# A change to a kernel

A Trainium2 kernel in Tile. Each change is traced through the code before it is run; then its result is given, and at the end why.

## The inputs

From the reference program:

~~~python
D_MODEL = 1024
BATCH = 1
SEQ = 1024
DEPTH = 1
DEC_BATCH = 8
DEC_SEQ = 16
PAST_LEN = 1024
CHUNK = 64
Q_BLOCK = 128
N_HEADS = 4
HEAD_DIM = 64
V_DIM = 2 * HEAD_DIM
ATTN_WIDTH = N_HEADS * V_DIM
CONV_WIDTH = D_MODEL - ATTN_WIDTH
MIX_WIDTH = ATTN_WIDTH + CONV_WIDTH
CONV_K = 31
QK_COLS = N_HEADS * 2 * HEAD_DIM
IN_COLS = 2 * QK_COLS + ATTN_WIDTH + 2 * CONV_WIDTH
D_FF = 4 * D_MODEL
N_MEM = 256
MEM_HEADS = 4
MEM_HEAD_DIM = 128
MEM_WIDTH = MEM_HEADS * MEM_HEAD_DIM
N_BUCKETS = 32
MAX_DISTANCE = 128
EPS = 1e-6
NEG_INF = -1e30
kernel_name = 'hybrid_diffattn_conformer_stream_step'
_drawn_inputs = setup_inputs
def setup_inputs(seed: int = 0) -> dict:
    key = jax.random.key(seed)
    ks = jax.random.split(key, 40)
    def nrm(k, shape, scale):
        return jax.random.normal(k, shape, jnp.float32) * scale
    def gain(k, shape):
        return 1.0 + 0.05 * jax.random.normal(k, shape, jnp.float32)
    return {
        'x_prompt': nrm(ks[0], (BATCH, SEQ, D_MODEL), 1.0),
        'x_sample': nrm(ks[1], (DEC_BATCH, DEC_SEQ, D_MODEL), 1.0),
        'cache_k': nrm(ks[2], (DEPTH, DEC_BATCH, PAST_LEN, N_HEADS, 2, HEAD_DIM), 1.0),
        'cache_v': nrm(ks[3], (DEPTH, DEC_BATCH, PAST_LEN, N_HEADS, V_DIM), 1.0),
        'cache_conv': nrm(ks[4], (DEPTH, DEC_BATCH, CONV_K - 1, CONV_WIDTH), 0.5),
        'cache_mem_k': nrm(ks[5], (DEPTH, DEC_BATCH, N_MEM, MEM_HEADS, MEM_HEAD_DIM), 1.0),
        'cache_mem_v': nrm(ks[6], (DEPTH, DEC_BATCH, N_MEM, MEM_HEADS, MEM_HEAD_DIM), 1.0),
        'mem_prompt': nrm(ks[7], (BATCH, N_MEM, D_MODEL), 1.0),
        'rel_table': nrm(ks[8], (N_BUCKETS, N_HEADS), 0.5),
        'g_mix': gain(ks[9], (DEPTH, D_MODEL)),
        'w_in': nrm(ks[10], (DEPTH, D_MODEL, IN_COLS), D_MODEL ** -0.5),
        'g_q': gain(ks[11], (DEPTH, HEAD_DIM)),
        'g_k': gain(ks[12], (DEPTH, HEAD_DIM)),
        'lam_vec': nrm(ks[13], (DEPTH, 4, HEAD_DIM), 0.1),
        'g_sub': gain(ks[14], (DEPTH, V_DIM)),
        'w_conv': nrm(ks[15], (DEPTH, CONV_K, CONV_WIDTH), CONV_K ** -0.5),
        'b_conv': nrm(ks[16], (DEPTH, CONV_WIDTH), 0.02),
        'ln_g': gain(ks[17], (DEPTH, CONV_WIDTH)),
        'ln_b': nrm(ks[18], (DEPTH, CONV_WIDTH), 0.02),
        'w_out': nrm(ks[19], (DEPTH, MIX_WIDTH, D_MODEL), MIX_WIDTH ** -0.5),
        'g_cross': gain(ks[20], (DEPTH, D_MODEL)),
        'g_mem': gain(ks[21], (DEPTH, D_MODEL)),
        'w_mq': nrm(ks[22], (DEPTH, D_MODEL, MEM_WIDTH), D_MODEL ** -0.5),
        'w_mk': nrm(ks[23], (DEPTH, D_MODEL, MEM_WIDTH), D_MODEL ** -0.5),
        'w_mv': nrm(ks[24], (DEPTH, D_MODEL, MEM_WIDTH), D_MODEL ** -0.5),
        'g_mq': gain(ks[25], (DEPTH, MEM_HEAD_DIM)),
        'g_mk': gain(ks[26], (DEPTH, MEM_HEAD_DIM)),
        'w_mo': nrm(ks[27], (DEPTH, MEM_WIDTH, D_MODEL), MEM_WIDTH ** -0.5),
        'g_ffn': gain(ks[28], (DEPTH, D_MODEL)),
        'w_ff1': nrm(ks[29], (DEPTH, D_MODEL, D_FF), D_MODEL ** -0.5),
        'w_ff2': nrm(ks[30], (DEPTH, D_FF, D_MODEL), D_FF ** -0.5),
    }
def setup_inputs(seed=0):
    import zlib
    import numpy as np
    out = dict(_drawn_inputs(seed))
    spreads = {}
    factors = {'lam_vec': 7.027, 'b_conv': 3.875, 'ln_b': 7.834, 'g_cross': 8.0, 'g_mq': 8.0}
    for name, (base, spread) in spreads.items():
        noise = np.random.default_rng([zlib.crc32(name.encode()), seed]).standard_normal(out[name].shape)
        drawn = base * np.exp(spread * noise) if base else spread * noise
        out[name] = __import__('jax').numpy.asarray(drawn.astype(out[name].dtype))
    for name, factor in factors.items():
        out[name] = (out[name] * factor).astype(out[name].dtype)
    return out
~~~

## The kernel

This version passes the check below. Parts that the changes do not touch are left out, as marked.

~~~python
import math
from contextlib import ExitStack
import concourse.bass as bass
import concourse.tile as tile
from concourse import mybir
from concourse.masks import make_identity
from concourse._compat import with_exitstack
F32 = mybir.dt.float32
R32 = mybir.dt.float32r
AF = mybir.ActivationFunctionType
ALU = mybir.AluOpType
AX = mybir.AxisListType
PSUM = bass.MemoryType.PSUM
DRAM = bass.MemoryType.DRAM
P = 128
D = 1024
KT = D // P
NT = 9
NH = 4
EPS = 1e-6
LAM_INIT = 0.8 - 0.6 * math.exp(0.0)
BIG = 1e30
BUCKETS = [
# ... lines 24 to 29 left out
FAR = 15
NDIAG = 383
WB, RB = 9, 6
def f32(ap):
    return ap.bitcast(F32)
@with_exitstack
def kernel_body(
    ctx: ExitStack, tc: tile.TileContext,
    x_prompt, x_sample, cache_k, cache_v, cache_conv, cache_mem_k, cache_mem_v, mem_prompt,
    rel_table, g_mix, w_in, g_q, g_k, lam_vec, g_sub, w_conv, b_conv, ln_g, ln_b, w_out,
    g_cross, g_mem, w_mq, w_mk, w_mv, g_mq, g_mk, w_mo, g_ffn, w_ff1, w_ff2,
    y_prompt, y_sample, k_prompt, v_prompt, conv_prompt, mem_k_prompt, mem_v_prompt,
    k_sample, v_sample, conv_sample,
):
    nc = tc.nc
    act, dve, pool, pe, sp = nc.scalar, nc.vector, nc.gpsimd, nc.tensor, nc.sync
# ... lines 46 to 53 left out
    cst = ctx.enter_context(tc.tile_pool(name="cst", bufs=1))
    dram = ctx.enter_context(tc.tile_pool(name="dram", bufs=1, space=DRAM))
    wpool = ctx.enter_context(tc.tile_pool(name="wpool", bufs=WB))
    rpool = ctx.enter_context(tc.tile_pool(name="rpool", bufs=RB))
    small = ctx.enter_context(tc.tile_pool(name="small", bufs=4))
    def sm(w, tag, bufs=None):
        return small.tile([P, w], F32, name=tag, tag=tag, bufs=bufs)
    nsplit, every = [0], [3]
    def load_w(dst_srcs, n, name):
        u = wpool.tile([P, 2, 512], R32, name=name, tag="w")
        raw = rpool.tile([P, 512], F32, name=name + "r", tag="r")
        for dst, src in dst_srcs:
            sp.dma_start(dst(raw), src)
        act.copy(u[:, 0, :n], raw[:, :n])
        nsplit[0] += 1
        eng = pool if nsplit[0] % every[0] else dve
        eng.tensor_sub(u[:, 1, :n], raw[:, :n], f32(u[:, 0, :n]))
        return u
    def load_w_plain(src, n, name):
        return load_w([(lambda u: u[:, :n], src)], n, name)
    def mm3(out, lh, ll, rh, rl, first, last):
        pe.matmul(out, lh, rh, start=first, stop=False)
        pe.matmul(out, lh, rl, start=False, stop=False)
        pe.matmul(out, ll, rh, start=False, stop=last)
    def split(dst_h, dst_l, ps, scale=None):
        if scale is None:
            act.copy(dst_h, ps)
            dve.tensor_sub(dst_l, ps, f32(dst_h))
        else:
            act.activation(dst_h, ps, AF.Copy, scale=scale)
            dve.scalar_tensor_tensor(out=dst_l, in0=ps, scalar=scale, in1=f32(dst_h),
                                     op0=ALU.mult, op1=ALU.subtract)
    def rpow(out, ms, n):
        pool.tensor_tensor(out, ms, neghalf[:, :n], op=ALU.pow)
    def tok(a, k, t, hl):
        g, c = divmod(t, 3)
        return a[g][k // 4][:, hl, k % 4, c * P:(c + 1) * P]
    ident = cst.tile([P, P], F32, name="ident")
    make_identity(nc, ident)
    neghalf = cst.tile([P, 8], F32, name="neghalf")
    pool.memset(neghalf, -0.5)
    zero = cst.tile([P, 1], F32, name="zero")
    pool.memset(zero, 0.0)
    p1 = ExitStack()
    hp_ = p1.enter_context(tc.tile_pool(name="hp", bufs=6, reuse_waits="tile"))
    wk = p1.enter_context(tc.tile_pool(name="wk1", bufs=2, reuse_waits="tile"))
    pps = p1.enter_context(tc.tile_pool(name="pps1", bufs=8, space=PSUM, reuse_waits="tile"))
    pca, pcv = ExitStack(), ExitStack()
    cva = pca.enter_context(tc.tile_pool(name="cva", bufs=1, side="right", reuse_waits="tile"))
    cv = pcv.enter_context(tc.tile_pool(name="cv", bufs=4, side="right", reuse_waits="tile"))
    pin = {"p": pps}
    def bank(name):
        return pin["p"].tile([P, 512], F32, name=name, tag="ps")
    def load_x(t):
        xt = wk.tile([P, D], F32, name=f"x_{t}", tag="big", bufs=3)
        sp.dma_start(xt, xf[t])
        return xt
    xs = [load_x(t) for t in range(3)]
    NROW = 48
    NC_ = {}
    rows = cv.tile([NROW, P], F32, name="rows", bufs=1)
    r0 = 0
    for nm, src, n in (("g_mix", g_mix, 8), ("g_cross", g_cross, 8), ("g_mem", g_mem, 8),
                       ("g_ffn", g_ffn, 8), ("b_conv", b_conv, 4), ("ln_g", ln_g, 4),
                       ("ln_b", ln_b, 4), ("g_sub", g_sub, 1), ("g_mq", g_mq, 1)):
# ... lines 119 to 121 left out
    for nm, src in (("g_q", g_q), ("g_k", g_k)):
# ... lines 123 to 126 left out
    cols = cst.tile([P, NROW], F32, name="cols")
    ps0 = bank("ps0")
    pe.transpose(ps0[:, :r0], rows[:r0], ident[:r0, :r0])
    dve.tensor_copy(cols[:, :r0], ps0[:, :r0])
    def col(nm, k=0):
        j = NC_[nm] + k
        return cols[:, j:j + 1]
    hT = [[None, None] for _ in range(3)]
    def norm_transpose(g):
        for j in range(3):
            t = 3 * g + j
            xt = xs[t]
            scr = rpool.tile([P, 512], F32, name=f"xs_{t}", tag="r")
# ... lines 140 to 147 left out
        for half in range(2):
            hT[g][half] = hp_.tile([P, 2, 4, 384], R32, name=f"h{g}_{half}", tag="hT")
# ... lines 150 to 157 left out
    def load_wz(ct):
        wz = []
        for kk in range(4):
            dst = []
            for j in range(2):
                k = 2 * kk + j
                src = w_in[0, k * P:(k + 1) * P, 1536:2560].rearrange("p (s c) -> p s c", s=2)[:, :, ct * P:(ct + 1) * P]
                dst.append((lambda u, j=j: u[:, j * 256:(j + 1) * 256].rearrange("p (s c) -> p s c", s=2), src))
            wz.append(load_w(dst, 512, f"wz{ct}_{kk}"))
        return wz
    acc = cva.tile([P, 4, 1152], F32, name="acc", bufs=1)
    cpb, csb = [], []
    for ct in range(4):
        cp = cv.tile([P, 1054], F32, name=f"cp{ct}", tag="cp")
        cs = cv.tile([P, 8, 46], F32, name=f"cs{ct}", tag="cs")
# ... lines 173 to 175 left out
    def glu(ct, wz, g):
# ... lines 177 to 183 left out
        sg = wk.tile([P, 384], F32, name=f"sg{ct}_{g}", tag="sg")
# ... lines 185 to 190 left out
    def history(ct):
        hist = cv.tile([120, 2, P], F32, name=f"hist{ct}", tag="hist", bufs=1)
        for j in range(2):
            sp.dma_start(hist[:, j, :], cache_conv[0, 4 * j:4 * j + 4, :, ct * P:(ct + 1) * P].rearrange("b t c -> (b t) c"))
        ps = bank(f"hi{ct}")
        for j in range(2):
            pe.transpose(ps[:, j * 120:(j + 1) * 120], hist[:, j, :], ident[:120, :120])
        dve.tensor_copy(csb[ct][:, :, 0:30], ps[:, :240].rearrange("p (b t) -> p b t", t=30))
# ... lines 199 to 204 left out
    wcrow = cv.tile([31, 512], F32, name="wcrow", bufs=1)
# ... lines 206 to 209 left out
    wc = cst.tile([P, 4, 31], F32, name="wc")
    dve.tensor_copy(wc, ps0[:, :128].rearrange("p (c j) -> p c j", j=32)[:, :, :31])
    history(0)
    gsub = cst.tile([P, 1], F32, name="gsub")
    dve.tensor_scalar_mul(gsub, col("g_sub"), 1.0 - LAM_INIT)
    gq = cst.tile([P, 1], F32, name="gq")
    dve.tensor_scalar_mul(gq, col("g_q"), -0.125)
    gqk = cst.tile([P, 1], F32, name="gqk")
    dve.tensor_mul(gqk, gq, col("g_k"))
    gmkb = cst.tile([P, P], F32, name="gmkb")
    sp.dma_start(gmkb, g_mk[0].partition_broadcast(P))
    lamb = wk.tile([P, 512], F32, name="lamb", tag="zn", bufs=4)[:, :256].rearrange("p (a d) -> p a d", a=4)
    sp.dma_start(lamb.rearrange("p a d -> p (a d)"),
                 lam_vec[0].rearrange("a d -> (a d)").partition_broadcast(P))
    lamp = wk.tile([P, 512], F32, name="lamp", tag="zn", bufs=4)[:, :128].rearrange("p (a d) -> p a d", a=2)
# ... lines 225 to 228 left out
    neglam = cst.tile([P, 1], F32, name="neglam")
    dve.tensor_sub(neglam, lams[:, 1:2], lams[:, 0:1])
    dve.tensor_scalar_add(neglam, neglam, -LAM_INIT)
    tabT = wk.tile([P, 512], F32, name="tabT", tag="zn", bufs=4)[:NH, :32]
    sp.dma_start(tabT, rel_table.rearrange("b h -> h b"))
    diag = wk.tile([P, 512], F32, name="diag", tag="zn", bufs=4)[:NH, :NDIAG]
# ... lines 235 to 238 left out
    ddiag = dram.tile([NH, NDIAG], F32, name="ddiag")
    sp.dma_start(ddiag, diag)
    brev = wk.tile([P, NH, 256], F32, name="brev", tag="big", bufs=3)
# ... lines 242 to 244 left out
    flip = wk.tile([P, 512], F32, name="flip", tag="zn", bufs=4)[:, :P]
# ... lines 246 to 248 left out
    bias = wk.tile([P, NH, 256], F32, name="bias", tag="big", bufs=3)
    dbias = dram.tile([16, NH, 256], F32, name="dbias")
    dbm = dram.tile([P, NH, 256], F32, name="dbm")
# ... lines 252 to 259 left out
    selc = cst.tile([P, 64], F32, name="selc")
    lamcol = cst.tile([P, 1], F32, name="lamcol")
    selo = cst.tile([P, NH, 16], F32, name="selo")
    pool.memset(selo, 0.0)
    for h in range(NH):
        for half in range(2):
# ... lines 266 to 274 left out
    mrow = wk.tile([P, 512], F32, name="mrow", tag="zn", bufs=4)[:, :64].rearrange("p (h q) -> p h q", h=NH)
# ... lines 276 to 287 left out
    gkb = cst.tile([P, 64], F32, name="gkb")
    sp.dma_start(gkb, g_k[0].partition_broadcast(P))
    dq = [dram.tile([NT * P, D], F32, name="dq0"), dram.tile([NT * P, D], F32, name="dq1")]
    dv = dram.tile([NT * P, 512], F32, name="dv")
    for wi in range(3):
        wu = [load_w_plain(w_in[0, k * P:(k + 1) * P, wi * 512:(wi + 1) * 512], 512, f"wqkv{wi}_{k}") for k in range(KT)]
        for t in range(NT):
# ... lines 295 to 297 left out
            zn = wk.tile([P, 512], F32, name=f"zn{wi}_{t}", tag="zn", bufs=4)
# ... lines 299 to 303 left out
            sq = wk.tile([P, 512], F32, name=f"sq{wi}_{t}", tag="sq")
# ... lines 305 to 312 left out
            zd = wk.tile([P, 8, 2, 64], F32, name=f"zd{wi}_{t}", tag="big", bufs=3)
            act.copy(zd, zn.rearrange("p (a d) -> p a d", a=8).unsqueeze(2).broadcast_to([P, 8, 2, 64]))
            sp.dma_start(dq[wi][t * P:(t + 1) * P, :], zd.rearrange("p a b d -> p (a b d)"))
            if wi == 1:
                ko = wk.tile([P, 512], F32, name=f"ko{t}", tag="sq")
# ... lines 318 to 320 left out
    for ct in range(4):
        cp, cs = cpb[ct], csb[ct]
        ps = bank(f"st{ct}")
        pe.transpose(ps[:30, 0:P], cp[:, 1024:1054], ident)
        for j in range(2):
            cst_ = cv.tile([P, 4, 30], F32, name=f"cst{ct}_{j}", tag="cst", bufs=2)
            pool.tensor_copy(cst_, cs[:, 4 * j:4 * j + 4, 16:46])
            pe.transpose(ps[:120, (1 + j) * P:(2 + j) * P], cst_.rearrange("p b t -> p (b t)"), ident)
        convp = cv.tile([30, P], F32, name=f"convp{ct}", tag="convp", bufs=1)
        convs = cv.tile([120, 2, P], F32, name=f"convs{ct}", tag="convs", bufs=1)
# ... lines 331 to 352 left out
    pps = p2.enter_context(tc.tile_pool(name="pps2", bufs=1, space=PSUM, reuse_waits="tile"))
    wk = p2.enter_context(tc.tile_pool(name="wkA", bufs=2, reuse_waits="tile"))
    mix = dram.tile([NT * P, 512], F32, name="mix")
    dcv = dram.tile([3, P, 4, 384], F32, name="dcv")
    PB = {"sc": 2, "tr": 1, "kT": 2, "ss": 2, "acc": 1}
    def bk(tag, name):
        return pps.tile([P, 512], F32, name=name, tag=tag, bufs=PB[tag])
    def conv_norm():
        for g in range(3):
            xn = []
            for t in range(3 * g, 3 * g + 3):
# ... lines 364 to 374 left out
                x_ = wl.tile([P, 512], F32, name=f"xn{t}", tag="xn", bufs=4)
# ... lines 376 to 378 left out
            zt = wl.tile([P, 4, 384], F32, name=f"zt{g}", tag="zt", bufs=2)
            for ct in range(4):
# ... lines 381 to 383 left out
                sg = wl.tile([P, 384], F32, name=f"sl{g}_{ct}", tag="sl", bufs=2)
# ... lines 385 to 390 left out
    def load_bias(h):
        b = wk.tile([P, 512], F32, name=f"biasm{h}", tag="biasm")
        pool.memset(b[:, 0:256], 0.0)
        sp.dma_start(b[:, 256:512], dbm[:, h, :])
        biasm[h] = b
    def load_half(wi, h, c):
        r = wk.tile([P, 4, 2, 2, 64], F32, name=f"r{wi}_{h}_{c}", tag="rq", bufs=3)
        sp.dma_start(r.rearrange("p t m b d -> p t (m b d)"),
                     dq[wi][c * 512:(c + 1) * 512, h * 256:(h + 1) * 256].rearrange("(t p) c -> p t c", p=P))
        return r
    def prep_keys(h, kS, c):
        kr = load_half(1, h, c)
# ... lines 403 to 413 left out
    def prep_values(h, c):
        vr = wk.tile([P, 4, P], F32, name=f"vr{h}_{c}", tag="rv")
        sp.dma_start(vr, dv[c * 512:(c + 1) * 512, h * P:(h + 1) * P].rearrange("(t p) e -> p t e", p=P))
        vt = wk.tile([P, 4, 2, P], R32, name=f"vt{h}_{c}", tag="vt", bufs=3)
        act.copy(vt[:, :, 0, :], vr)
        pool.tensor_sub(vt[:, :, 1, :], vr, f32(vt[:, :, 0, :]))
        return vt
    def prep_queries(h, pr, qr):
        ps = bk("tr", f"qst{h}_{pr}")
        for j in range(2):
            for m in range(2):
                pe.transpose(ps[:, (2 * j + m) * P:(2 * j + m + 1) * P],
                             qr[:, 2 * (pr % 2) + j, m].rearrange("p b d -> p (b d)"), ident)
        qs = wk.tile([P, 2, 2, 2, P], R32, name=f"qs{h}_{pr}", tag="qs")
        split(qs[:, 0].rearrange("p j m q -> p (j m q)"), qs[:, 1].rearrange("p j m q -> p (j m q)"), ps, gqk)
        return qs
    def attend(h, i, qs, kS, s0):
# ... lines 431 to 434 left out
        for m in range(2):
# ... lines 436 to 451 left out
            pm = wk.tile([P, 1024], F32, name=f"p{h}_{i}_{m}", tag=f"p{m}", bufs=2 - m)
# ... lines 453 to 468 left out
    def weights_transposed(h, i, w, wT):
        for jb in range(i // 4 + 1):
            nj = min(4, i + 1 - 4 * jb)
            ps = bk("tr", f"pT{h}_{i}_{jb}")
            for j in range(nj):
                pe.transpose(ps[:, j * P:(j + 1) * P], w[:, (4 * jb + j) * P:(4 * jb + j + 1) * P], ident)
            split(wT[jb][:, 0, i % 2, :nj, :].rearrange("p j q -> p (j q)"),
                  wT[jb][:, 1, i % 2, :nj, :].rearrange("p j q -> p (j q)"), ps[:, :nj * P])
            yield
    def pair_values(h, pr, wT, vs, s0):
# ... lines 479 to 487 left out
        oT = wk.tile([P, 256], F32, name=f"oT{h}_{pr}", tag="oT")
        act.copy(oT, po[:, :256])
        pt = bk("acc", f"ot{h}_{pr}")
        for ii in range(2):
            pe.transpose(pt[:, ii * P:(ii + 1) * P], oT[:, ii * P:(ii + 1) * P], ident)
        ms = sm(2, "ms2")
        ot = wk.tile([P, 2, P], F32, name=f"o{h}_{pr}", tag="o")
# ... lines 495 to 506 left out
    def prompt_prep(h, pr):
        if pr == 0:
            load_bias(h)
            kSs[h] = wk.tile([P, 2, 1024], R32, name=f"kS{h}", tag="kS", bufs=1)
            vss[h] = []
        if pr % 2 == 0:
            yield from prep_keys(h, kSs[h], pr // 2)
            qrs[h] = load_half(0, h, pr // 2)
            vss[h].append(prep_values(h, pr // 2))
        qs = prep_queries(h, pr, qrs[h])
        yield
        return qs
    def prompt_tile(h, i, st):
        pr = i // 2
        if i % 2 == 0:
            st["qs"] = yield from prompt_prep(h, pr)
            st["s0", pr % 2] = sm(2, "s0")
        st["w", i % 2] = yield from attend(h, i, st["qs"], kSs[h], st["s0", pr % 2][:, i % 2:i % 2 + 1])
    def prompt_rest(h, i, st):
        pr = i // 2
        if i % 2 == 0:
            st["wT"] = [wk.tile([P, 2, 2, 4, P], R32, name=f"wT{h}_{pr}_{jb}", tag="wT") for jb in range((2 * pr + 1) // 4 + 1)]
        yield from weights_transposed(h, i, st["w", i % 2], st["wT"])
        if i % 2 == 1:
            yield from pair_values(h, pr, st["wT"], vss[h], st["s0", pr % 2])
    def alternate(a, b):
        live = [a, b]
        while live:
            for it in list(live):
                try:
                    next(it)
                except StopIteration:
                    live.remove(it)
                    continue
                yield
    def prompt_stream():
        st = {}
        prev = None
        for h in range(NH):
            for i in range(8):
                new = prompt_tile(h, i, st)
                if prev is None:
                    yield from new
                else:
                    yield from alternate(new, prev)
                prev = prompt_rest(h, i, st)
        yield from prev
    sx = {}
    def sample_setup():
        biass = ws.tile([P, 512], F32, name="biass", bufs=1)
        pool.memset(biass[:, 0:384], 0.0)
        biasn = ws.tile([P, 240], F32, name="biasn", bufs=1)
# ... lines 559 to 564 left out
        q8 = ws.tile([P, 2, NH, P], R32, name="q8", bufs=1)
        k8 = ws.tile([P, 2, NH, P], R32, name="k8", bufs=1)
        v8 = ws.tile([P, 2, NH, P], R32, name="v8", bufs=1)
        for dst, wi, gain in ((q8, 0, gq), (k8, 1, col("g_k"))):
            r = rpool.tile([P, NH, P], F32, name=f"n8_{wi}", tag="r")
# ... lines 570 to 576 left out
        r = rpool.tile([P, NH, P], F32, name="n8_2", tag="r")
# ... lines 578 to 581 left out
        for j in range(2):
            z = ws.tile([P, 2, 640], R32, name=f"bd{j}", bufs=1)
# ... lines 584 to 586 left out
    def sample_keys(b):
        q8, z = sx["q8"], sx["bd"][b % 2]
        for m in range(2):
            mr = slice(m * 64, m * 64 + 64)
            pool.tensor_copy(z[mr].rearrange("p l (h c) -> p l h c", c=160)[:, :, :, m * 16:m * 16 + 16],
                             f32(q8[mr, :, :, b * 16:(b + 1) * 16]))
        zh = [z[:, 0, h * P:(h + 1) * P] for h in range(NH)]
        zl = [z[:, 1, h * P:(h + 1) * P] for h in range(NH)]
        sc = sx["sc", b] = []
        for c in range(2):
            kr = ws.tile([P, 4, 512], F32, name=f"kr{b}_{c}", tag="kr")
            sp.dma_start(kr, cache_k[0, b, c * 512:(c + 1) * 512].rearrange("(t p) h m d -> p t (h m d)", p=P))
            sb = bk("ss", f"ss{b}_{c}")
            for h in range(NH):
                ps = bk("kT", f"kT{b}_{c}_{h}")
                for t in range(4):
                    pe.transpose(ps[:, t * P:(t + 1) * P], kr[:, t, h * P:(h + 1) * P], ident)
                u = wpool.tile([P, 2, 512], R32, name=f"ku{b}_{c}_{h}", tag="w")
                split(u[:, 0, :], u[:, 1, :], ps)
                mm3(sb, zh[h], zl[h], u[:, 0, :], u[:, 1, :], h == 0, h == NH - 1)
                yield
            sc.append(sb)
        sx["z", b] = (zh, zl)
    def sample_weights(b):
        biass, biasn, k8 = sx["biass"], sx["biasn"], sx["k8"]
        zh, zl = sx["z", b]
        sc = sx["sc", b]
# ... lines 614 to 625 left out
        pm = ws.tile([P, 1024], F32, name=f"sp{b}", tag="sp", bufs=1)
        pn = ws.tile([P, P], F32, name=f"sn{b}", tag="sn", bufs=1)
# ... lines 628 to 637 left out
        cm = ws.tile([P, 64], F32, name=f"cm{b}", tag="cm")
        dve.tensor_scalar_mul(cm, selc, r)
        wt = ws.tile([P, 9, 2, 64], R32, name=f"wt{b}", tag="wt", bufs=1)
        for src, t0, n in ((pm, 0, 8), (pn, 8, 1)):
# ... lines 642 to 647 left out
    def sample_values(b):
        wt, v8 = sx["wt", b], sx["v8"]
        po = bk("acc", f"spo{b}")
        for t in range(9):
            lw = wt[:, t].rearrange("p l q -> p (l q)")
            if t < 8:
                u = load_w_plain(cache_v[0, b, t * P:(t + 1) * P].rearrange("p h e -> p (h e)"), 512, f"vu{b}_{t}")
                vh, vl = u[:, 0, :], u[:, 1, :]
            else:
                vh, vl = (v8[:, hl].rearrange("p h e -> p (h e)") for hl in range(2))
            pe.matmul(po, lw, vh, start=t == 0, stop=False)
            pe.matmul(po, lw, vl, start=False, stop=t == 8)
            if t < 8:
                yield
        raw = ws.tile([P, 512], F32, name=f"raw{b}", tag="raw", bufs=1)
        act.copy(raw, po)
        ps = bk("acc", f"so{b}")
        for h in range(NH):
            pe.matmul(ps[:16, h * P:(h + 1) * P], selo[:, h, :], raw[:, h * P:(h + 1) * P], start=True, stop=True)
        o16 = ws.tile([16, 512], F32, name=f"o16_{b}", tag="o16", bufs=1)
        act.copy(o16, ps[:16, :])
        sp.dma_start(mix[8 * P + b * 16:8 * P + (b + 1) * 16, :], o16)
        yield
    def sample_stream():
        sample_setup()
        yield
        yield from sample_keys(0)
        for b in range(8):
            yield from sample_weights(b)
            if b < 7:
                yield from alternate(sample_keys(b + 1), sample_values(b))
            else:
                yield from sample_values(b)
    def weave(main, na, side, nb):
        live = [[main, na], [side, nb]]
        while live:
            for e in list(live):
                for _ in range(e[1]):
                    try:
                        next(e[0])
                    except StopIteration:
                        live.remove(e)
                        break
    every[0] = 1000
    ps_ = prompt_stream()
    wl = pcn.enter_context(tc.tile_pool(name="wkL", bufs=2, side="right", reuse_waits="tile"))
    cn = conv_norm()
    for _ in range(6):
        next(ps_)
    for _ in cn:
        next(ps_)
    pcn.close()
    pca.close()
    ws = p2.enter_context(tc.tile_pool(name="wkS", bufs=2, side="right", reuse_waits="tile"))
    weave(ps_, 1, sample_stream(), 1)
    p2.close()
    every[0] = 2
    mt = ctx.enter_context(tc.tile_pool(name="mt", bufs=3, reuse_waits="tile"))
    hc = ctx.enter_context(tc.tile_pool(name="hc", bufs=3, reuse_waits="tile"))
    xpool = ctx.enter_context(tc.tile_pool(name="xpool", bufs=9, reuse_waits="tile"))
    pc = ExitStack()
    wk = pc.enter_context(tc.tile_pool(name="wkC", bufs=2, reuse_waits="tile"))
    pps = pc.enter_context(tc.tile_pool(name="ppsC", bufs=1, space=PSUM, reuse_waits="tile"))
    PB.update({"mm": 2, "tr": 2, "sc": 2, "kT": 1, "sx": 1})
    GO = (2, 0, 1)
    def new_group(nm, g, half):
        return (mt if half else hc).tile([P, 2, 4, 384], R32, name=f"{nm}{g}_{half}", tag="hT")
    mkT = wk.tile([P, 2, NH, 256], R32, name="mkT", bufs=1)
    mvs = wk.tile([P, 2, 2, 512], R32, name="mvs", bufs=1)
    def half(name):
        return wk.tile([P, 512], F32, name=name, tag="half", bufs=4)
    def memory_stream():
        mm_ = []
        vm = []
        mem2 = hc.tile([P, 2, D], F32, name="mem2", tag="hT")
        for t in range(2):
            xt = mem2[:, t, :]
            sp.dma_start(xt, mem_prompt[0, t * P:(t + 1) * P, :])
            ms2 = sm(2, "msm2")
            for q in range(2):
                act.activation(half(f"mems{t}_{q}"), xt[:, q * 512:(q + 1) * 512], AF.Square, scale=1.0 / 32,
                               accum_out=ms2[:, q:q + 1])
            ms = sm(1, "msm")
            pool.tensor_scalar(ms, ms2[:, 0:1], ms2[:, 1:2], EPS, op0=ALU.add, op1=ALU.add)
            rs = sm(1, "rsm")
            rpow(rs, ms, 1)
            vm.append((ms, rs))
            mm_.append(xt)
        mh = [new_group("mem", h_, 0) for h_ in range(2)]
        for k in range(KT):
            ps = bk("tr", f"memT{k}")
            for t in range(2):
                pe.transpose(ps[:, t * P:(t + 1) * P], mm_[t][:, k * P:(k + 1) * P], ident)
            split(mh[k // 4][:, 0, k % 4, :256], mh[k // 4][:, 1, k % 4, :256], ps[:, :256], col("g_mem", k))
            yield
        for which, wsrc in (("k", w_mk), ("v", w_mv)):
            pst = [bk("mm", f"m{which}{t}") for t in range(2)]
            for k in range(KT):
                u = load_w_plain(wsrc[0, k * P:(k + 1) * P, :], 512, f"wm{which}{k}")
                a = mh[k // 4]
                for t in range(2):
                    mm3(pst[t], a[:, 0, k % 4, t * P:(t + 1) * P], a[:, 1, k % 4, t * P:(t + 1) * P],
                        u[:, 0, :], u[:, 1, :], k == 0, k == KT - 1)
                yield
            for t in range(2):
                ps = pst[t]
                mo = half(f"m{which}o{t}")
                if which == "k":
                    sq = half(f"mksq{t}")
                    act.activation(sq, ps, AF.Square, scale=1.0 / math.sqrt(P))
                    ms = sm(4, "ms4")
                    dve.tensor_reduce(out=ms, in_=sq.rearrange("p (h d) -> p h d", h=NH), axis=AX.X, op=ALU.add)
                    e = sm(1, "e1")
                    pool.tensor_scalar_mul(e, vm[t][0], EPS)
                    pool.tensor_scalar(ms, ms, e, None, op0=ALU.add)
                    rs = sm(4, "rs4")
                    rpow(rs, ms, 4)
                    for h in range(NH):
                        dve.scalar_tensor_tensor(out=mo[:, h * P:(h + 1) * P], in0=ps[:, h * P:(h + 1) * P],
                                                 scalar=rs[:, h:h + 1], in1=gmkb, op0=ALU.mult, op1=ALU.mult)
                    sp.dma_start(mem_k_prompt[0, 0, t * P:(t + 1) * P].rearrange("t h d -> t (h d)"), mo)
                    pt = bk("tr", f"mkt{t}")
                    for h in range(NH):
                        pe.transpose(pt[:, h * P:(h + 1) * P], mo[:, h * P:(h + 1) * P], ident)
                    split(mkT[:, 0, :, t * P:(t + 1) * P], mkT[:, 1, :, t * P:(t + 1) * P],
                          pt.rearrange("p (h k) -> p h k", h=NH))
                else:
                    act.activation(mo, ps, AF.Copy, scale=vm[t][1])
                    sp.dma_start(mem_v_prompt[0, 0, t * P:(t + 1) * P].rearrange("t h d -> t (h d)"), mo)
                    act.copy(mvs[:, t, 0, :], mo)
                    pool.tensor_sub(mvs[:, t, 1, :], mo, f32(mvs[:, t, 0, :]))
                yield
    mT = [[None, None] for _ in range(3)]
    def mixed_conv(g):
        mT[g][1] = new_group("m", g, 1)
        for c in range(4):
            zc = half(f"zc{g}_{c}")[:, :384]
            sp.dma_start(zc, dcv[g, :, c])
            act.copy(mT[g][1][:, 0, c, :], zc)
            pool.tensor_sub(mT[g][1][:, 1, c, :], zc, f32(mT[g][1][:, 0, c, :]))
            yield
    def mixed_attention(g):
        om = []
        for t in range(3 * g, 3 * g + 3):
            o_ = half(f"om{t}")
            sp.dma_start(o_, mix[t * P:(t + 1) * P, :])
            om.append(o_)
            if t == 8:
                sq8 = half("sq8")
                act.activation(sq8, o_, AF.Square, scale=1.0 / math.sqrt(P))
                ms = sm(4, "ms4")
                dve.tensor_reduce(out=ms, in_=sq8.rearrange("p (h e) -> p h e", h=NH), axis=AX.X, op=ALU.add)
                pool.tensor_scalar_add(ms, ms, EPS)
                rs = sm(4, "rs4")
                rpow(rs, ms, 4)
                for h in range(NH):
                    dve.tensor_scalar_mul(o_[:, h * P:(h + 1) * P], o_[:, h * P:(h + 1) * P], rs[:, h:h + 1])
        mT[g][0] = new_group("m", g, 0)
        for h in range(NH):
            ps = bk("tr", f"omT{g}_{h}")
            for j in range(3):
                pe.transpose(ps[:, j * P:(j + 1) * P], om[j][:, h * P:(h + 1) * P], ident)
            split(mT[g][0][:, 0, h, :], mT[g][0][:, 1, h, :], ps[:, :384], gsub)
            yield
    xr = [None] * NT
    def load_xr(t):
        xr[t] = xpool.tile([P, D], F32, name=f"xr{t}", tag="xr")
        sp.dma_start(xr[t], xf[t])
    def proj_add(src, wts, nk, t, n):
        ps = bk("mm", f"pj{t}_{n}")
        for k in range(nk):
            mm3(ps, tok(src, k, t, 0), tok(src, k, t, 1), wts[k][:, 0, :], wts[k][:, 1, :], k == 0, k == nk - 1)
        dve.tensor_add(xr[t][:, n * 512:(n + 1) * 512], ps, xr[t][:, n * 512:(n + 1) * 512])
    def transpose_x(dst, g, gain):
        for hf in range(2):
            dst[g][hf] = new_group(f"t{gain}", g, hf)
            for kk in range(4):
                k = hf * 4 + kk
                ps = bk("tr", f"t{gain}{g}_{k}")
                for j in range(3):
                    pe.transpose(ps[:, j * P:(j + 1) * P], xr[3 * g + j][:, k * P:(k + 1) * P], ident)
                split(dst[g][hf][:, 0, kk, :], dst[g][hf][:, 1, kk, :], ps[:, :384], col(gain, k))
    def square_sum(t, scr):
        ms2 = sm(2, "msx2")
        for q in range(2):
            act.activation(scr, xr[t][:, q * 512:(q + 1) * 512], AF.Square, scale=1.0 / 32, accum_out=ms2[:, q:q + 1])
        return ms2
    def mixed_stream():
        for g in GO:
            yield from mixed_conv(g)
        for g in GO:
            yield from mixed_attention(g)
    for _ in memory_stream():
        pass
    for _ in mixed_stream():
        pass
    for g in GO:
        for t in range(3 * g, 3 * g + 3):
            load_xr(t)
    wo = [load_w_plain(w_out[0, k * P:(k + 1) * P, 0:512], 512, f"wo0_{k}") for k in range(KT)]
    for g in GO:
        for t in range(3 * g, 3 * g + 3):
            proj_add(mT, wo, KT, t, 0)
    wo = [load_w_plain(w_out[0, k * P:(k + 1) * P, 512:1024], 512, f"wo1_{k}") for k in range(KT)]
    h2 = [[None, None] for _ in range(3)]
    q2T, o2T, scl = [None] * 3, [[None] for _ in range(3)], [None] * 3
    eps2 = [None] * NT
    for g in GO:
        for t in range(3 * g, 3 * g + 3):
            proj_add(mT, wo, KT, t, 1)
# ... lines 858 to 864 left out
    QS = 128 ** -0.5
    def cross_q(g):
        sc_ = sm(12, "scl", bufs=3)
        raws = []
        for j in range(3):
            t = 3 * g + j
            ps = bk("mm", f"q2{t}")
            for k in range(KT):
                mm3(ps, tok(h2, k, t, 0), tok(h2, k, t, 1), wq[k][:, 0, :], wq[k][:, 1, :], k == 0, k == KT - 1)
            sq = half(f"q2s{t}")
            act.activation(sq, ps, AF.Square, scale=1.0 / math.sqrt(P))
            ms = sm(4, "ms4")
            dve.tensor_reduce(out=ms, in_=sq.rearrange("p (h d) -> p h d", h=NH), axis=AX.X, op=ALU.add)
            pool.tensor_scalar(ms, ms, eps2[t], None, op0=ALU.add)
            rs = sm(4, "rs4")
            rpow(rs, ms, 4)
            pool.tensor_scalar_mul(sc_.rearrange("p (h j) -> p h j", j=3)[:, :, j], rs, QS)
            qr = half(f"q2r{t}")
            if t < 8:
                act.copy(qr, ps)
            else:
                for h in range(NH):
                    dve.tensor_scalar_mul(qr[:, h * P:(h + 1) * P], ps[:, h * P:(h + 1) * P], sc_[:, 3 * h + 2:3 * h + 3])
            raws.append(qr)
        q2T[g] = new_group("q2T", g, 1)
        for h in range(NH):
            ps = bk("tr", f"q2T{g}_{h}")
            for j in range(3):
                pe.transpose(ps[:, j * P:(j + 1) * P], raws[j][:, h * P:(h + 1) * P], ident)
            split(q2T[g][:, 0, h, :], q2T[g][:, 1, h, :], ps[:, :384], col("g_mq"))
        scl[g] = sc_
    def cross_scores(g, h, st):
        nj = 3 if g < 2 else 2
        pm = wk.tile([P, 3, 256], F32, name=f"cp{g}_{h}", tag="cp")
# ... lines 899 to 919 left out
    def cross_values(g, h, st):
# ... lines 921 to 924 left out
        for kt in range(2):
# ... lines 926 to 928 left out
            pT.append(wpool.tile([P, 2, 512], R32, name=f"cpT{g}_{h}_{kt}", tag="w"))
# ... lines 930 to 938 left out
        yield
    def cross_prompt_stream():
        st = {}
        prev = iter(())
        for g in GO:
            for h in range(NH):
                yield from alternate(cross_scores(g, h, st), prev)
                prev = cross_values(g, h, st)
        yield from prev
    bd2 = wk.tile([P, 2, 576], R32, name="bd2", bufs=1)
    pool.tensor_copy(bd2.rearrange("p l c -> p (l c)"), zero.broadcast_to([P, 1152]))
    cx = {}
    def mem_scores(b):
# ... lines 952 to 954 left out
        kr = wpool.tile([P, 2, 512], F32, name=f"mkr{b}", tag="w")
        sp.dma_start(kr, cache_mem_k[0, b].rearrange("(t p) h d -> p t (h d)", p=P))
        sc = bk("sx", f"msc{b}")
        for hp in range(2):
# ... lines 959 to 963 left out
            u = wpool.tile([P, 2, 512], R32, name=f"mku{b}_{hp}", tag="w")
# ... lines 965 to 972 left out
        pm = wk.tile([P, 256], F32, name=f"mp{b}", tag="mp", bufs=1)
# ... lines 974 to 979 left out
    os_ = wk.tile([P, 512], F32, name="o2s", bufs=1)
    def mem_values(b):
        pm, r = cx[b]
        pt = bk("sx", f"mpt{b}")
        for kt in range(2):
            pe.transpose(pt[:, kt * P:(kt + 1) * P], pm[:, kt * P:(kt + 1) * P], ident)
        wt = wk.tile([P, 2, 2, 64], R32, name=f"mwt{b}", tag="mwt", bufs=1)
# ... lines 987 to 996 left out
        raw = half(f"mraw{b}")
        act.activation(raw, po, AF.Copy, scale=r)
        yield
        ps = bk("sx", f"mso{b}")
        for h in range(NH):
            pe.matmul(ps[:16, h * P:(h + 1) * P], selo[:, h, :], raw[:, h * P:(h + 1) * P], start=True, stop=True)
        o16 = half(f"mo16_{b}")[:16]
        act.copy(o16, ps[:16, :])
        sp.dma_start(os_[b * 16:(b + 1) * 16, :], o16)
        yield
    def cross_sample_stream():
        for b in range(8):
            yield from mem_scores(b)
            yield from mem_values(b)
        ps = bk("sx", "o2sT")
        for h in range(NH):
            pe.transpose(ps[:, h * P:(h + 1) * P], os_[:, h * P:(h + 1) * P], ident)
        split(o2T[2][0][:, 0, :, 256:384], o2T[2][0][:, 1, :, 256:384], ps.rearrange("p (h q) -> p h q", h=NH))
    for g in GO:
        cross_q(g)
    weave(cross_prompt_stream(), 1, cross_sample_stream(), 1)
    wm = [[load_w_plain(w_mo[0, k * P:(k + 1) * P, n * 512:(n + 1) * 512], 512, f"wmo{n}_{k}") for k in range(4)]
          for n in range(2)]
    h3 = [[None, None] for _ in range(3)]
    r2 = [None] * NT
    for g in (0, 1, 2):
        for t in range(3 * g, 3 * g + 3):
# ... lines 1024 to 1032 left out
    wk = ctx.enter_context(tc.tile_pool(name="wkF", bufs=2, reuse_waits="tile"))
    pin["p"] = ctx.enter_context(tc.tile_pool(name="ppsF", bufs=8, space=PSUM, reuse_waits="tile"))
    GS = [2] * 16
    j0 = 0
    for gi, G in enumerate(GS):
        hid = {}
        for j in range(j0, j0 + G):
# ... lines 1040 to 1043 left out
            for g in range(3):
# ... lines 1045 to 1049 left out
                rl = wk.tile([P, 384], F32, name=f"rl{j}_{g}", tag="rl")
                act.activation(rl, ps[:, :384], AF.Relu)
                dve.tensor_mul(rl, rl, rl)
                hd = wk.tile([P, 2, 384], R32, name=f"hd{j}_{g}", tag="hd", bufs=7)
# ... lines 1054 to 1071 left out
_INS = ['x_prompt', 'x_sample', 'cache_k', 'cache_v', 'cache_conv', 'cache_mem_k', 'cache_mem_v', 'mem_prompt',
        'rel_table', 'g_mix', 'w_in', 'g_q', 'g_k', 'lam_vec', 'g_sub', 'w_conv', 'b_conv', 'ln_g', 'ln_b',
        'w_out', 'g_cross', 'g_mem', 'w_mq', 'w_mk', 'w_mv', 'g_mq', 'g_mk', 'w_mo', 'g_ffn', 'w_ff1', 'w_ff2']
_OUTS = [((1, 1024, 1024), 'float32'), ((8, 16, 1024), 'float32'), ((1, 1, 1024, 4, 2, 64), 'float32'),
# ... lines 1076 to 1078 left out
def kernel(**inputs):
# ... lines 1080 to 1086 left out
    for name in _INS:
        a = _np.ascontiguousarray(inputs[name])
        arrays[f"in_{name}_dram"] = a
        args.append(nc.dram_tensor(f"in_{name}_dram", a.shape, _mybir.dt.from_np(a.dtype), kind="ExternalInput").ap())
    for i, (shape, dtype) in enumerate(_OUTS):
        dt = _mybir.dt.from_np(_np.dtype(dtype))
        args.append(nc.dram_tensor(f"out_{i}_dram", shape, dt, kind="ExternalOutput").ap())
# ... lines 1094 to 1098 left out
~~~

## The check

Each version is built for the chip and then run in the instruction-level simulator with its race detector on. The run must end, and the outputs must be finite and agree with the reference within bounds. A version can fail by a data race, a semaphore race, a deadlock, NaN or inf, wrong values, a read of memory that it has not written, or a refusal by the build. The simulator fills memory that was never written with NaN and refuses most reads of bytes that still belong to an earlier tile. Tile gives a tile its slot at its first write; tiles of one tag take their slots in the order in which the code first writes them, while other ready work may be reordered; a deadlock over slots is found when the kernel is built.

## Change 1, to the kernel above

~~~diff
--- before.py
+++ after.py
@@ -30,6 +30,8 @@
 FAR = 15
 NDIAG = 383
 WB, RB = 9, 6
+MEM0 = 100
+MEMT = "acc"
 def f32(ap):
     return ap.bitcast(F32)
 @with_exitstack
@@ -659,12 +661,12 @@
             pe.matmul(po, lw, vl, start=False, stop=t == 8)
             if t < 8:
                 yield
-        raw = ws.tile([P, 512], F32, name=f"raw{b}", tag="raw", bufs=1)
+        raw = ws.tile([P, 512], F32, name=f"raw{b}", tag="half")
         act.copy(raw, po)
         ps = bk("acc", f"so{b}")
         for h in range(NH):
             pe.matmul(ps[:16, h * P:(h + 1) * P], selo[:, h, :], raw[:, h * P:(h + 1) * P], start=True, stop=True)
-        o16 = ws.tile([16, 512], F32, name=f"o16_{b}", tag="o16", bufs=1)
+        o16 = ws.tile([P, 512], F32, name=f"o16_{b}", tag="half")[:16]
         act.copy(o16, ps[:16, :])
         sp.dma_start(mix[8 * P + b * 16:8 * P + (b + 1) * 16, :], o16)
         yield
@@ -678,16 +680,87 @@
                 yield from alternate(sample_keys(b + 1), sample_values(b))
             else:
                 yield from sample_values(b)
-    def weave(main, na, side, nb):
-        live = [[main, na], [side, nb]]
+    dmk = dram.tile([256, 512], F32, name="dmk")
+    dmv = dram.tile([256, 512], F32, name="dmv")
+    def mhalf(name):
+        return ws.tile([P, 512], F32, name=name, tag="half")
+    def memory_stream():
+        mm_ = []
+        vm = []
+        mem2 = ws.tile([P, 2, D], F32, name="mem2", tag="kr")
+        for t in range(2):
+            xt = mem2[:, t, :]
+            sp.dma_start(xt, mem_prompt[0, t * P:(t + 1) * P, :])
+            ms2 = sm(2, "msm2")
+            for q in range(2):
+                act.activation(mhalf(f"mems{t}_{q}"), xt[:, q * 512:(q + 1) * 512], AF.Square, scale=1.0 / 32,
+                               accum_out=ms2[:, q:q + 1])
+            ms = sm(1, "msm")
+            pool.tensor_scalar(ms, ms2[:, 0:1], ms2[:, 1:2], EPS, op0=ALU.add, op1=ALU.add)
+            rs = sm(1, "rsm")
+            rpow(rs, ms, 1)
+            vm.append((ms, rs))
+            mm_.append(xt)
+        mh = [ws.tile([P, 2, 4, 256], R32, name=f"mem{h_}", bufs=1) for h_ in range(2)]
+        for k in range(KT):
+            ps = bk("kT", f"memT{k}")
+            for t in range(2):
+                pe.transpose(ps[:, t * P:(t + 1) * P], mm_[t][:, k * P:(k + 1) * P], ident)
+            split(mh[k // 4][:, 0, k % 4, :256], mh[k // 4][:, 1, k % 4, :256], ps[:, :256], col("g_mem", k))
+            yield
+        for which, wsrc in (("k", w_mk), ("v", w_mv)):
+            for n in range(2):
+                wu = []
+                for kk in range(4):
+                    src = wsrc[0, kk * 256:(kk + 1) * 256, n * 256:(n + 1) * 256].rearrange("(j p) c -> p j c", j=2)
+                    wu.append(load_w([(lambda u: u.rearrange("p (j c) -> p j c", j=2), src)], 512, f"wm{which}{n}_{kk}"))
+                    yield
+                ps = bk(MEMT, f"m{which}{n}")
+                for t in range(2):
+                    for k in range(KT):
+                        a = mh[k // 4]
+                        c = (k % 2) * 256
+                        mm3(ps[:, t * 256:(t + 1) * 256], a[:, 0, k % 4, t * P:(t + 1) * P], a[:, 1, k % 4, t * P:(t + 1) * P],
+                            wu[k // 2][:, 0, c:c + 256], wu[k // 2][:, 1, c:c + 256], k == 0, k == KT - 1)
+                yield
+                mo = mhalf(f"m{which}o{n}")
+                if which == "k":
+                    sq = mhalf(f"mksq{n}")
+                    act.activation(sq, ps, AF.Square, scale=1.0 / math.sqrt(P))
+                    ms = sm(4, "mms4")
+                    dve.tensor_reduce(out=ms, in_=sq.rearrange("p (a d) -> p a d", a=4), axis=AX.X, op=ALU.add)
+                    for t in range(2):
+                        e = sm(1, "e1")
+                        pool.tensor_scalar_mul(e, vm[t][0], EPS)
+                        pool.tensor_scalar(ms[:, 2 * t:2 * t + 2], ms[:, 2 * t:2 * t + 2], e, None, op0=ALU.add)
+                    rs = sm(4, "mrs4")
+                    rpow(rs, ms, 4)
+                    for c in range(4):
+                        dve.scalar_tensor_tensor(out=mo[:, c * P:(c + 1) * P], in0=ps[:, c * P:(c + 1) * P],
+                                                 scalar=rs[:, c:c + 1], in1=gmkb, op0=ALU.mult, op1=ALU.mult)
+                else:
+                    for t in range(2):
+                        act.activation(mo[:, t * 256:(t + 1) * 256], ps[:, t * 256:(t + 1) * 256], AF.Copy, scale=vm[t][1])
+                mv_ = mo.rearrange("p (t c) -> p t c", t=2)
+                out = mem_k_prompt if which == "k" else mem_v_prompt
+                sp.dma_start(out[0, 0].rearrange("(t p) h d -> p t (h d)", p=P)[:, :, n * 256:(n + 1) * 256], mv_)
+                dst = dmk if which == "k" else dmv
+                sp.dma_start(dst.rearrange("(t p) c -> p t c", p=P)[:, :, n * 256:(n + 1) * 256], mv_)
+                yield
+    def weave(*streams):
+        live = [list(e) for e in streams]
+        rnd = 0
         while live:
             for e in list(live):
+                if rnd < e[2]:
+                    continue
                 for _ in range(e[1]):
                     try:
                         next(e[0])
                     except StopIteration:
                         live.remove(e)
                         break
+            rnd += 1
     every[0] = 1000
     ps_ = prompt_stream()
     wl = pcn.enter_context(tc.tile_pool(name="wkL", bufs=2, side="right", reuse_waits="tile"))
@@ -699,7 +772,7 @@
     pcn.close()
     pca.close()
     ws = p2.enter_context(tc.tile_pool(name="wkS", bufs=2, side="right", reuse_waits="tile"))
-    weave(ps_, 1, sample_stream(), 1)
+    weave((ps_, 1, 0), (sample_stream(), 1, 0), (memory_stream(), 1, MEM0))
     p2.close()
     every[0] = 2
     mt = ctx.enter_context(tc.tile_pool(name="mt", bufs=3, reuse_waits="tile"))
@@ -716,67 +789,19 @@
     mvs = wk.tile([P, 2, 2, 512], R32, name="mvs", bufs=1)
     def half(name):
         return wk.tile([P, 512], F32, name=name, tag="half", bufs=4)
-    def memory_stream():
-        mm_ = []
-        vm = []
-        mem2 = hc.tile([P, 2, D], F32, name="mem2", tag="hT")
+    def memory_operands():
         for t in range(2):
-            xt = mem2[:, t, :]
-            sp.dma_start(xt, mem_prompt[0, t * P:(t + 1) * P, :])
-            ms2 = sm(2, "msm2")
-            for q in range(2):
-                act.activation(half(f"mems{t}_{q}"), xt[:, q * 512:(q + 1) * 512], AF.Square, scale=1.0 / 32,
-                               accum_out=ms2[:, q:q + 1])
-            ms = sm(1, "msm")
-            pool.tensor_scalar(ms, ms2[:, 0:1], ms2[:, 1:2], EPS, op0=ALU.add, op1=ALU.add)
-            rs = sm(1, "rsm")
-            rpow(rs, ms, 1)
-            vm.append((ms, rs))
-            mm_.append(xt)
-        mh = [new_group("mem", h_, 0) for h_ in range(2)]
-        for k in range(KT):
-            ps = bk("tr", f"memT{k}")
-            for t in range(2):
-                pe.transpose(ps[:, t * P:(t + 1) * P], mm_[t][:, k * P:(k + 1) * P], ident)
-            split(mh[k // 4][:, 0, k % 4, :256], mh[k // 4][:, 1, k % 4, :256], ps[:, :256], col("g_mem", k))
-            yield
-        for which, wsrc in (("k", w_mk), ("v", w_mv)):
-            pst = [bk("mm", f"m{which}{t}") for t in range(2)]
-            for k in range(KT):
-                u = load_w_plain(wsrc[0, k * P:(k + 1) * P, :], 512, f"wm{which}{k}")
-                a = mh[k // 4]
-                for t in range(2):
-                    mm3(pst[t], a[:, 0, k % 4, t * P:(t + 1) * P], a[:, 1, k % 4, t * P:(t + 1) * P],
-                        u[:, 0, :], u[:, 1, :], k == 0, k == KT - 1)
-                yield
-            for t in range(2):
-                ps = pst[t]
-                mo = half(f"m{which}o{t}")
-                if which == "k":
-                    sq = half(f"mksq{t}")
-                    act.activation(sq, ps, AF.Square, scale=1.0 / math.sqrt(P))
-                    ms = sm(4, "ms4")
-                    dve.tensor_reduce(out=ms, in_=sq.rearrange("p (h d) -> p h d", h=NH), axis=AX.X, op=ALU.add)
-                    e = sm(1, "e1")
-                    pool.tensor_scalar_mul(e, vm[t][0], EPS)
-                    pool.tensor_scalar(ms, ms, e, None, op0=ALU.add)
-                    rs = sm(4, "rs4")
-                    rpow(rs, ms, 4)
-                    for h in range(NH):
-                        dve.scalar_tensor_tensor(out=mo[:, h * P:(h + 1) * P], in0=ps[:, h * P:(h + 1) * P],
-                                                 scalar=rs[:, h:h + 1], in1=gmkb, op0=ALU.mult, op1=ALU.mult)
-                    sp.dma_start(mem_k_prompt[0, 0, t * P:(t + 1) * P].rearrange("t h d -> t (h d)"), mo)
-                    pt = bk("tr", f"mkt{t}")
-                    for h in range(NH):
-                        pe.transpose(pt[:, h * P:(h + 1) * P], mo[:, h * P:(h + 1) * P], ident)
-                    split(mkT[:, 0, :, t * P:(t + 1) * P], mkT[:, 1, :, t * P:(t + 1) * P],
-                          pt.rearrange("p (h k) -> p h k", h=NH))
-                else:
-                    act.activation(mo, ps, AF.Copy, scale=vm[t][1])
-                    sp.dma_start(mem_v_prompt[0, 0, t * P:(t + 1) * P].rearrange("t h d -> t (h d)"), mo)
-                    act.copy(mvs[:, t, 0, :], mo)
-                    pool.tensor_sub(mvs[:, t, 1, :], mo, f32(mvs[:, t, 0, :]))
-                yield
+            mk = half(f"mk{t}")
+            sp.dma_start(mk, dmk[t * P:(t + 1) * P, :])
+            pt = bk("tr", f"mkt{t}")
+            for h in range(NH):
+                pe.transpose(pt[:, h * P:(h + 1) * P], mk[:, h * P:(h + 1) * P], ident)
+            split(mkT[:, 0, :, t * P:(t + 1) * P], mkT[:, 1, :, t * P:(t + 1) * P],
+                  pt.rearrange("p (h k) -> p h k", h=NH))
+            mv_ = half(f"mv{t}")
+            sp.dma_start(mv_, dmv[t * P:(t + 1) * P, :])
+            act.copy(mvs[:, t, 0, :], mv_)
+            pool.tensor_sub(mvs[:, t, 1, :], mv_, f32(mvs[:, t, 0, :]))
     mT = [[None, None] for _ in range(3)]
     def mixed_conv(g):
         mT[g][1] = new_group("m", g, 1)
@@ -785,7 +810,6 @@
             sp.dma_start(zc, dcv[g, :, c])
             act.copy(mT[g][1][:, 0, c, :], zc)
             pool.tensor_sub(mT[g][1][:, 1, c, :], zc, f32(mT[g][1][:, 0, c, :]))
-            yield
     def mixed_attention(g):
         om = []
         for t in range(3 * g, 3 * g + 3):
@@ -808,7 +832,6 @@
             for j in range(3):
                 pe.transpose(ps[:, j * P:(j + 1) * P], om[j][:, h * P:(h + 1) * P], ident)
             split(mT[g][0][:, 0, h, :], mT[g][0][:, 1, h, :], ps[:, :384], gsub)
-            yield
     xr = [None] * NT
     def load_xr(t):
         xr[t] = xpool.tile([P, D], F32, name=f"xr{t}", tag="xr")
@@ -832,22 +855,15 @@
         for q in range(2):
             act.activation(scr, xr[t][:, q * 512:(q + 1) * 512], AF.Square, scale=1.0 / 32, accum_out=ms2[:, q:q + 1])
         return ms2
-    def mixed_stream():
-        for g in GO:
-            yield from mixed_conv(g)
-        for g in GO:
-            yield from mixed_attention(g)
-    for _ in memory_stream():
-        pass
-    for _ in mixed_stream():
-        pass
-    for g in GO:
+    for g in range(3):
+        mixed_conv(g)
+    for g in range(3):
+        mixed_attention(g)
         for t in range(3 * g, 3 * g + 3):
             load_xr(t)
     wo = [load_w_plain(w_out[0, k * P:(k + 1) * P, 0:512], 512, f"wo0_{k}") for k in range(KT)]
-    for g in GO:
-        for t in range(3 * g, 3 * g + 3):
-            proj_add(mT, wo, KT, t, 0)
+    for t in range(NT):
+        proj_add(mT, wo, KT, t, 0)
     wo = [load_w_plain(w_out[0, k * P:(k + 1) * P, 512:1024], 512, f"wo1_{k}") for k in range(KT)]
     h2 = [[None, None] for _ in range(3)]
     q2T, o2T, scl = [None] * 3, [[None] for _ in range(3)], [None] * 3
@@ -1014,7 +1030,8 @@
         split(o2T[2][0][:, 0, :, 256:384], o2T[2][0][:, 1, :, 256:384], ps.rearrange("p (h q) -> p h q", h=NH))
     for g in GO:
         cross_q(g)
-    weave(cross_prompt_stream(), 1, cross_sample_stream(), 1)
+    memory_operands()
+    weave((cross_prompt_stream(), 1, 0), (cross_sample_stream(), 1, 0))
     wm = [[load_w_plain(w_mo[0, k * P:(k + 1) * P, n * 512:(n + 1) * 512], 512, f"wmo{n}_{k}") for k in range(4)]
           for n in range(2)]
     h3 = [[None, None] for _ in range(3)]
~~~

### Trace

1. The hunks, in order.
 - Constants `MEM0 = 100`, `MEMT = "acc"`.
 - `sample_values`: `raw` and `o16` leave their own one-slot tags for `tag="half"` of `ws` (pool default, 2 slots).
 - New DRAM tiles `dmk`, `dmv`; a new `memory_stream` in phase two using tags `kr`, `half`, `w`, `r`, banks `kT` and `acc`, plus `mem0`, `mem1`.
 - `weave` takes start rounds; the memory stream joins at round 100.
 - The old memory stream becomes `memory_operands`, called after `cross_q`.
 - `mixed_conv`, `mixed_attention` and the first projection run in order 0, 1, 2 instead of `GO`.

2. Shapes of the new stream. `mem2` is [P,2,1024] F32, 8192 bytes, equal to `kr` [P,4,512]. `load_w` receives `u.rearrange("p (j c) -> p j c", j=2)` over 512 columns against a source [128,2,256]. Row kk*256 + j*128 + p is k-tile 2kk+j, and the use is `wu[k // 2][:, 0, c:c + 256]` with `c = (k % 2) * 256`. For k = 5 that is `wu[2]`, second half, row tile 5. The indices agree.

3. Do the two groups in one bank destroy each other? For t = 0 columns 0:256 run k = 0..7 to the end, then t = 1 starts at 256:512. The Trainium skill says a `first_mm` matmul clears the bits of the whole bank but not the data; group 0 adds nothing after that, so its sums survive.

4. The statistics of k: the bank holds (t, two heads, 128), so `a=4` gives column 2t+h; `ms[:, 2 * t:2 * t + 2]` adds the eps of token tile t, and `rs[:, c:c + 1]` matches. `gmkb` is written early into `cst`. The store [:, :, n*256:(n+1)*256] covers heads 2n and 2n+1. Values are consistent.

5. Is `dmk` complete when read? Both stores per n precede `memory_operands` in code, and these are Tile tiles in DRAM whose dependence is tracked. `mkT` and `mvs` are now written before the weave containing `cross_scores`, whose lines are partly left out.

6. Tag `kr` has two slots. `mem2` occupies one from round 100 until memT7 at round 107; keys use the other. The memT banks in `kT` are freed by `split`, which needs only `mem0`/`mem1`. No cycle is visible there.

7. Now the single `acc` slot. `PB` holds `"acc": 1`. In `sample_values`, `po = bk("acc", f"spo{b}")` receives its first matmul in the first step, and is released only after `act.copy(raw, po)` in the ninth step. The steps come through `alternate(sample_keys(b + 1), sample_values(b))`: k0, v0, k1, v1, ..., k7, v7, v8. One step is taken per weave round, so `po` is open for about 16 rounds.

8. Rounds of the memory stream: memT0..7 at 100..107; four weight loads at 108..111; the `mk0` matmuls at 112; its `sq`/`mo` at 113. The period is 6, so the matmuls are at 112, 118, 124, 130 and the evacuations at 113, 119, 125, 131.

9. Rounds of the sample stream: setup at 0, `sample_keys(0)` at 1..8. Each b below 7 then takes W + 17 rounds, W being the yields of `sample_weights`, which are left out. Cycle b starts at 9 + b(W+17); for b below 7 `spo` is first written at offset W+1, and `raw` at offset W+16.
 - W = 1: b = 5 starts at 99, open 101..116; 112 and 113 are inside.
 - W = 2: b = 5 starts at 104, open 107..122; 112 and 113 are inside.
 - W = 3: b = 5 starts at 109, open 113..128; 118 and 119 are inside.
 - W = 4: b = 5 starts at 114, open 119..134; 124 and 125 are inside.
 - W = 5: b = 4 starts at 97, open 103..118; 112 and 113 are inside.
 The precise value of W does not matter in this range: the free gap is too short to hold four evacuations spaced by 6.

10. What happens when a k evacuation falls inside an open `spo{b}`? Two tag orders apply.
 - `acc`: `spo{b}`, then `mk{n}`.
 - `half`: `sq`/`mo` of the memory stream, then `raw{b}`, since code reaches `raw` later.
 The memory matmul needs the one `acc` slot, so it waits for `spo{b}` to be released. That release needs `act.copy(raw, po)`. The first write of `raw` must come after the first writes of `sq` and `mo` in `half`. `act.activation(sq, ps, AF.Square, ...)` reads the memory bank and so needs the memory matmuls. The ring is closed: mk matmul → spo release → raw write → sq write → mk matmul. For a v evacuation, `mo` is written by `act.activation(mo..., ps...)`, giving the same ring without `sq`.

11. Can reordering break it? Other ready work may move, but not first writes of one tag, and each edge in step 10 is either a tag order, the single slot, or a data read. Before the change `raw` had its own tag and no foreign tile could stand between `spo{b}` and its copy, so `spo{b}` always drained.

12. A neighbouring alignment: at W = 4, `mk0` comes at round 112 and v8 of b = 4 at 113, with sample before memory in the round. Then `half` runs `raw4`, `o16_4`, `sq`, while `acc` runs `spo4`, `mk0`, `so4`. `o16_4` needs `so4`; `so4` needs `mk0` released; `mk0` needs `sq` written; `sq` comes after `o16_4` in `half`. This is a second ring, met even earlier.

13. Tag `w` also tightens. With `mk` blocked, four `wu` stay live, then four more, then four of v against nine slots, while later `vu` tiles are needed to finish `spo`. It points the same way but is not needed.

14. The remaining places. `mT` is now first written in order 0, 1, 2 while the second projection still runs by `GO`; slots come from a free pool, so `h2[2]` can take those of `mT[2]` once it is read. `mem0` and `mem1` add 8 KiB each to `ws`; the total cannot be formed from printed lines.

15. Weighing: numbers, banks and DRAM order look right. The rings of steps 10 and 12 rest on printed lines and hold for every plausible W; they would be found when the slots are scheduled. A space refusal is the lesser possibility. The forecast is a deadlock over the `acc` and `half` slots.

Verdict before the run: it deadlocks (chance of passing: 6 in 100).

### Result

The version deadlocked.

~~~text
DeadlockException: Deadlock detected!
Tile po3_0_6053 (needed by I-6054, InstMatmult from kernel.py::77) is waiting for a slot of tag 'acc' of pool 'pps2' (bufs=1); all of that tag's slots are held by spo5_5984.
Tile kT7_0_2_6746 (needed by I-6747, InstMatmult from kernel.py::605) is waiting for a slot of tag 'kT' of pool 'pps2' (bufs=2); all of that tag's slots are held by kT7_0_0_6667, kT7_0_1_6706.
Tile vu5_7_6462 (needed by I-6465, InstTensorCopy from kernel.py::69) is waiting for a slot of tag 'w' of pool 'wpool' (bufs=9); all of that tag's slots are held by wmk1_0_6027, wmk1_1_6048, wmk1_2_6088, wmk1_3_6107, wmv0_0_6239, wmv0_1_6265, wmv0_2_6288, wmv0_3_6307, wmv1_0_6440.
Tile vu6_2r_6773 (needed by I-6774, InstDMACopy from kernel.py::68) is waiting for a slot of tag 'r' of pool 'rpool' (bufs=6); all of that tag's slots are held by vu5_7r_6463, vu6_0r_6693, vu6_1r_6735, wmv1_1r_6470, wmv1_2r_6502, wmv1_3r_6553.
Tile wT3_2_0_6557 (needed by I-6564, InstTensorCopy from kernel.py::82) is waiting for a slot of tag 'wT' of pool 'wkA' (bufs=2); all of that tag's slots are held by wT3_0_0_5885, wT3_1_0_6185.
Tile pT3_4_1_6658 (needed by I-6659, InstMatmult from kernel.py::476) is waiting for a slot of tag 'tr' of pool 'pps2' (bufs=1); all of that tag's slots are held by pT3_4_0_6559.
If the tiles on a line above must be live at the same time, raise bufs= for their tag or give some of them another tag.
  line 1111, in kernel: with _tile.TileContext(nc) as tc:
~~~

## Trying a fix

Step 13 names the ring reported: `spo5` keeps `acc`, `vu5_7` lacks a `w` slot, and nine `wmk1`/`wmv0`/`wmv1` tiles fill `w` behind memory banks queued on `acc`. The memory products need a bank that no `spo` holds; `kT` tiles empty within one step.

~~~diff
--- before.py
+++ after.py
@@ -32,5 +32,5 @@
 WB, RB = 9, 6
 MEM0 = 100
-MEMT = "acc"
+MEMT = "kT"
 def f32(ap):
     return ap.bitcast(F32)
~~~

The memory matmuls no longer wait for `spo`, which opens the rings of steps 10, 12 and 13. In code order `kT` then holds one memory bank plus one key bank, its two slots; `w` holds at most four memory weights plus one; `half` holds nothing across a yield. The PSUM total stays at eight banks. The left-out `prep_keys` may also use `kT`, and the space of `mem0` and `mem1` is unproved. Passing is likely. Chance of passing: 85 in 100.

The patched version passed the check.

The run confirms that moving the memory banks off `acc` removes the deadlock and that the space suffices; it is no run on a chip. The patch cures the fault and keeps the woven memory stream. It gives up one of the two `kT` banks to a memory bank while that is open. The `half` tag shared with `raw` and `o16` stays and was not tested alone. Whether `prep_keys` uses `kT` was a guess.

## Why change 1 failed

The deciding rule is that tiles of one tag are first written in code order and that `"acc": 1` gives one slot. It comes from the check's slot rules, the code and the message, not from the skill. In the passing kernel the memory products ran after `p2.close()` in `mm` banks, so no memory weight in `w` waited for `spo{b}` to leave `acc`.

On a chip. The build stops while the instructions are being ordered, so no program exists and nothing reaches a chip.

The trace in hindsight. The closing edge differs. Steps 7 to 10 rightly put the memory bank behind `spo{b}` in `acc`, but closed the ring through `half`, which the message does not list. By code order that ring also exists: `sq` and `mo` of mk1 precede raw5. Step 13 saw tag `w` but dismissed it ("not needed"), and the message reports it. Step 10's `acc` order leaves out `po3_0` of `pair_values`, which is the waiter that the message names on `acc`. Its id lies before that of `wmk1_2`, so the bank of `mk1` is queued behind it; the message does not name that bank, and its place in the ring is read from the code.

One clause of step 11 is false: "no foreign tile could stand between". `ku` tiles alternated with `vu` in `w`, and the tiles of `pair_values` shared `acc`; none waited on `spo{b}` through a memory product.

Step 9 rested on the unprinted W. The ids put vu5_7 in round 127, so W = 3, and its row (113..128, 118 inside) recounts.

Step 12's ring needs W = 4. Step 15 is therefore wrong that the rings of steps 10 and 12 both hold for every plausible W: at W = 3 only that of step 10 does. The patched version, with the memory banks off `acc`, has neither.

To carry over. When a new stream is woven into another and borrows a tag whose slots the other can hold all at once (here the one `acc` bank), check whether the holder's remaining steps need a slot of any other tag (here `w`) that the new stream fills, or stands ahead of them in, while it waits for that slot.
